# A change to a kernel

A Trainium2 kernel in raw Bass. Each change is traced through the code before it is run; then its result is given, and at the end why.

## The inputs

From the reference program:

~~~python
D_MODEL = 1024
BATCH = 1
SEQ = 256
DEPTH = 1
CHUNK = 64
GM_GROUPS = 8
GM_GROUP_DIM = D_MODEL // GM_GROUPS
GM_WIDTH = GM_GROUPS * GM_GROUP_DIM
GM_BLOCK = 128
DN_HEADS = 8
DN_DK = 128
DN_DV = 128
DN_KEY = DN_HEADS * DN_DK
DN_VAL = DN_HEADS * DN_DV
DN_CONV = 4
MOE_GROUPS = 4
MOE_EXPERTS_PER_GROUP = 8
N_EXPERTS = MOE_GROUPS * MOE_EXPERTS_PER_GROUP
MOE_TOPK = 2
D_EXPERT = D_MODEL // 2
MOE_BLOCK = 128
LN_EPS = 1e-5
RMS_EPS = 1e-6
L2_EPS = 1e-6
DEEPNORM_ALPHA = (2 * DEPTH) ** 0.25
DEEPNORM_BETA = (8 * DEPTH) ** -0.25
IN_SIZES = (2 * GM_WIDTH, 2 * DN_KEY + DN_VAL, DN_VAL, DN_HEADS, DN_HEADS, D_MODEL, D_MODEL)
IN_WIDTH = 2 * GM_WIDTH + 2 * DN_KEY + 2 * DN_VAL + 2 * DN_HEADS + 2 * D_MODEL
DEPTH_2 = 2
EPS = 1e-6
BLOCK = 128
MLA_HEADS = 8
MLA_Q_LORA = 256
MLA_KV_LORA = 128
MLA_NOPE = 64
MLA_ROPE = 32
MLA_V = 64
ROPE_BASE = 10000.0
DIL_HEADS = 8
DIL_HEAD_DIM = 64
DIL_PATTERNS = ((128, 1), (512, 4), (2048, 16))
SWA_Q_HEADS = 16
def setup_inputs(seed=0):
    out = dict(first_inputs(seed))
    for name, value in second_inputs(seed + 1).items():
        if name != "x":
            out[name + "_2"] = value
    return out
def setup_inputs(seed=0):
    import zlib
    import numpy as np
    out = dict(_drawn_inputs(seed))
    spreads = {}
    factors = {'b_in': 8.0,
     'gm_ln_g': 8.0,
     'gm_ln_b': 8.0,
     'gm_b_s': 6.979,
     'dn_norm_w': 8.0,
     'b_rg': 8.0,
     'b_re': 8.0,
     'e_q_norm_2': 7.219,
     'e_kv_norm_2': 4.369,
     'ffn_norm_2': 2.984,
     'o_sinks_2': 3.844}
    for name, (base, spread) in spreads.items():
        noise = np.random.default_rng([zlib.crc32(name.encode()), seed]).standard_normal(out[name].shape)
        drawn = base * np.exp(spread * noise) if base else spread * noise
        out[name] = __import__('jax').numpy.asarray(drawn.astype(out[name].dtype))
    for name, factor in factors.items():
        out[name] = (out[name] * factor).astype(out[name].dtype)
    return out
~~~

## The kernel

This version passes the check below. Parts that the changes do not touch are left out, as marked.

~~~python
from contextlib import ExitStack
import numpy as np
import concourse.bass as bass
from concourse import mybir
F32 = mybir.dt.float32
F16 = mybir.dt.float16
I32 = mybir.dt.int32
U32 = mybir.dt.uint32
F32R = mybir.dt.float32r
ALU = mybir.AluOpType
ACT = mybir.ActivationFunctionType
AX = mybir.AxisListType
P = 128
T = 256
NB = T // P
D = 1024
KD = D // P
# ... lines 18 to 37 left out
NORMS = ("ln_in", "ln1", "ln2", "att0", "ffn0", "att1", "ffn1", "final")
SECTIONS = {"mla": HEADS, "dil": HEADS, "swa": SWA_HEADS}
SLOTS = 6
MIXER_PAIRS = 44
MIXER_SLOTS = 4
SLOT = 4096
PAGES = 13
PAGE = KD * T
# ... lines 46 to 52 stand in the diff
NCOLS = _at
ROWS = {"a_log": 0, "dt_bias": 8, "b_a": 16, "b_b": 24, "b_router": 32, "sinks": 68}
NROWS = 84
HALF = D // 2
CHUNK_SIZE = SLOT // 2
TABLES = ("identity", "ones", "cumulate", "before")
# ... lines 59 to 75 left out
    mult = sum(((dist >= 0) & (dist <= w) & (dist % r == 0)).astype(int) for w, r in ((128, 1), (512, 4), (2048, 16)))
# ... lines 77 to 92 left out
    for part in ("gm_v", "gm_u", "gate_a"):
        items += [(part, 0), (part, 1)]
    items += [("w_pa", 0), ("w_pa", 1)]
    for part in ("dn_k", "dn_q", "dn_v", "dn_z", "gate_b"):
        items += [(part, 0), (part, 1)]
    items += [("w_pb", 0), ("w_pb", 1), ("w_o", 0), ("w_o", 1)]
    before = len(items)
# ... lines 100 to 106 left out
def build(nc, io, out, phases=3):
    items, moe_first = stream_items()
    item_no = {it: n for n, it in enumerate(items)}
    with ExitStack() as ctx:
# ... lines 111 to 120 left out
        def S(name):
            name = shared(name)[0]
            if name not in sems:
                sems[name] = ctx.enter_context(nc.semaphore(name))
            return sems[name]
        def V(name, n):
            return S(name), shared(name)[1] + n
# ... lines 128 to 139 left out
        psum = ctx.enter_context(nc.psum_tensor("psum", [P, 8, BANK], F32))
# ... lines 141 to 146 left out
        def page(n, count=1):
            return pages[:, n * PAGE:(n + count) * PAGE]
        def fm(n):
            return page(n).rearrange("p (k t) -> p k t", t=T)
        def tm(n):
            return page(n).rearrange("p (b d) -> p b d", b=NB)
        def piece(ap, n):
            return ap[:, n % NB, n // NB * HALF:(n // NB + 1) * HALF]
# ... lines 155 to 162 left out
        def col(name, k=0):
            c = COLS[name] + k
            return cols[:, c:c + 1]
# ... lines 166 to 179 left out
        ident, ones = table("identity"), table("ones")
# ... lines 181 to 188 left out
        def bank_of(name, use=0):
            return psum[:, place[name][0], :]
        def await_full(eng, name):
            b, n = place[name]
            eng.wait_ge(full[b], n)
            return psum[:, b, :]
        def evacuated(name):
            return free[place[name][0]], place[name][1]
# ... lines 197 to 201 left out
        NEG_MAX, TOTAL, SINK_EXP = range(3)
        def part(name, start, size):
            return nc.alloc_sbuf_tensor_at(name, [P, size], F32R, offset=pages_at + 4 * start)[:]
# ... lines 205 to 214 left out
        PARTS = (("hi", "hi"), ("hi", "lo"), ("lo", "hi"))
# ... lines 216 to 220 left out
        h_part = {p_: ring_part(f"h_{p_}", (MIXER_SLOTS + 1) * SLOT + n * PAGE, PAGE).rearrange("p (k t) -> p k t", t=T)
                  for n, p_ in enumerate(("hi", "lo"))}
        htm = {p_: part(f"htm_{p_}", n * PAGE, PAGE).rearrange("p (b c) -> p b c", b=NB) for p_, n in (("hi", 1), ("lo", 5))}
        onehot = part("onehot", 8 * PAGE, NB * ASSIGN).rearrange("p (b s) -> p b s", b=NB)
        y_part = {p_: part(f"y_{p_}", 8 * PAGE + n * 2 * HALF, 2 * HALF).rearrange("p (r c) -> p r c", r=2)
                  for n, p_ in enumerate(("hi", "lo"))}
        spots = part("spots", 9 * PAGE + 2 * T, 2 * T).rearrange("p (r t) -> p r t", r=2)
        actT = page(9)[:, 0:2 * T].rearrange("p (r s) -> p r s", r=2)
        slot_table = page(11)[:, 1536:1536 + MAX_PASSES * 64].rearrange("p (c n) -> p c n", c=MAX_PASSES)
        slot_rows = page(11)[:, 1024:1536].rearrange("p (s b n) -> p s b n", s=2, b=NB)
        slot_vals = page(11)[:, 768:1024].rearrange("p (s b n) -> p s b n", s=2, b=NB)
# ... lines 232 to 244 stand in the diff
        X, XT, Y = chunks(5 * PAGE), chunks(9 * PAGE + PAGE // 2), chunks(9 * PAGE)
        LT, mix_t = chunks(12 * PAGE), chunks(12 * PAGE + PAGE // 2)
        G_rows = ab[:, 176:192]
        state = lambda c: page(5)[:, c % 2 * D:(c % 2 + 1) * D].rearrange("p (h d) -> p h d", d=P)
        o_square = lambda r, hh: page(3)[r, hh * BANK:(hh + 1) * BANK]
        o_sums, o_rstd = ab[:, 32:40], ab[:, 40:48]
        rows_of = lambda c: slice(CHUNK * (c % 2), CHUNK * (c % 2) + CHUNK)
# ... lines 252 to 269 left out
            def do(self, ins, name=None):
                if name is None:
                    self.n += 1
                    ins.then_inc(self.sem, 1)
                    self.last = (self.sem, self.n)
                elif name in place:
                    empty(ins, name)
                    self.last = (free[place[name][0]], place[name][1])
                else:
                    own = shared(name)[0]
                    self.counts[own] = self.counts.get(own, 0) + 1
                    ins.then_inc(S(name), 1)
                    self.last = (S(name), self.counts[own])
            def settle(self):
                self.eng.wait_ge(*self.last)
# ... lines 285 to 287 left out
        def _(pe):
            turn = [0]
            def take(name, bank=None):
                if bank is None:
                    bank = PROJ_BANKS[turn[0] % len(PROJ_BANKS)]
                    turn[0] += 1
                if uses[bank]:
                    pe.wait_ge(free[bank], uses[bank])
                uses[bank] += 1
                place[name] = (bank, uses[bank])
                return psum[:, bank, :]
            def give(ins, name):
                ins.then_inc(full[place[name][0]], 1)
# ... lines 301 to 306 left out
            def mm(o, lhsT, rhs, start, stop):
                return pe.matmul(o, lhsT, rhs, start=start, stop=stop, skip_group_check=True)
# ... lines 309 to 328 left out
            def project_split(part, item_names, highs=mix_highs, x=h_part, ready=None, between=None):
                for i, item in enumerate(item_names):
                    for pair in range(2):
                        split_unit(f"{part}{2 * i + pair}", item, pair, highs[pair], x, ready=None if i + pair else ready)
                        if between and pair == 0:
                            between()
# ... lines 335 to 379 left out
            def column_sums(name, src, nblocks, ready=None):
# ... lines 381 to 385 left out
                give(last, name)
            def transposes(name, srcs, bank=None):
                o = take(name, bank)
                for j, s in enumerate(srcs):
                    last = pe.transpose(o[:, j * P:(j + 1) * P], s, ident)
                give(last, name)
# ... lines 392 to 394 left out
                    transposes(f"{nm}_T{i}", [src[:, b, k * P:(k + 1) * P] for k in (2 * i, 2 * i + 1) for b in range(NB)])
            def spread_done(nm):
                def ready(i):
                    b, n = place[f"{nm}_T{i}"]
                    return free[b], n
# ... lines 400 to 418 stand in the diff
            project_split("gate_a", [("gate_a", 0)])
            column_sums("gm_var", fm(4), KD, lambda i: pe.wait_ge(*V("gm_squared", i + 1)))
            project_split("gate_a_", [("gate_a", 1)])
            for b in range(NB):
                for half in range(2):
# ... lines 424 to 430 left out
            for g2 in range(KD // 2):
                o = take(f"spatial{g2}")
# ... lines 433 to 495 left out
            for lv in range(5):
                for g in range(2):
                    if lv:
                        pe.wait_ge(*evacuated(f"Z{lv - 1}_{g}"))
# ... lines 500 to 502 left out
                for g in range(2):
                    pe.wait_ge(*evacuated(f"Y{lv}_{g}"))
                    if lv:
                        pe.wait_ge(*evacuated(f"ZT{lv - 1}_{g}"))
# ... lines 507 to 509 left out
            for g in range(2):
                pe.wait_ge(*evacuated(f"ZT4_{g}"))
# ... lines 512 to 532 left out
            for g in range(2):
                for b in range(2):
                    pe.wait_ge(*evacuated(f"wc{g}_{b}"))
            pe.wait_ge(*V("qd_ready", 1))
            pe.wait_ge(*V("kdec_ready", 1))
            def turn_heads(b):
                for hh in range(2):
                    for c in (2 * b, 2 * b + 1):
                        pe.wait_ge(*evacuated(f"o{c}_{hh}"))
# ... lines 542 to 586 left out
            for b in range(NB):
                for k in range(KD):
                    if b == 0 and k % 2 == 0:
                        pe.wait_ge(*spread_done("ln1")(k // 2))
# ... lines 591 to 694 left out
            with pe.If(most > CAP):
# ... lines 696 to 698 left out
                pe.sem_inc(S("more_y"), 1)
# ... lines 700 to 713 left out
            for n in range(4):
                pe.sem_inc(full[4 + n], 1)
# ... lines 716 to 753 left out
            def ffn(nm, layer):
# ... lines 755 to 760 left out
                def gate_up(j, steps):
# ... lines 762 to 765 left out
                    for half in range(2):
                        for k in range(KD):
                            if j == 0 and half == 0 and k % 2 == 0:
                                pe.wait_ge(*spread_done(nm)(k // 2))
# ... lines 770 to 823 left out
            pe.wait_ge(*evacuated("cqT"))
# ... lines 825 to 832 left out
            pe.wait_ge(*evacuated("ckvT"))
# ... lines 834 to 881 left out
            for k in range(KD):
                if k % 2 == 0:
                    pe.wait_ge(*spread_done("att1")(k // 2))
# ... lines 885 to 918 left out
        def _(act_e):
            st = Steps(act_e, "act_step")
            tables_at = [None]
            def use_tables(name):
                if tables_at[0] != name:
                    tables_at[0] = name
                    if name == "ln_exp":
                        act_e.preload_act_table_set("natural_log_exp_and_others")
                    else:
                        act_e.preload_act_table(name)
            def act(o, i, func, name=None, **kw):
                if func in (ACT.Ln, ACT.Exp):
                    use_tables("ln_exp")
                elif func in (ACT.Silu, ACT.Gelu, ACT.Sigmoid):
                    use_tables(func)
                st.do(act_e.activation(o, i, func, **kw), name)
            def layer_rstd(no):
                use_tables("ln_exp")
                act_e.wait_ge(*V("layer_stats", no + 1))
# ... lines 938 to 945 left out
            def split_high(count):
                while highs[0] < count:
                    item, c, high, _, size = split_pairs[highs[0]]
                    n = item_no[item]
                    act_e.wait_ge(landed[slot_no(n)], 16 * nth_landing(n))
                    if highs[0] >= 2:
                        done = split_pairs[highs[0] - 2][3]
                        if len(done) == 2:
                            act_e.wait_ge(*V(*done))
                        else:
                            await_full(act_e, *done)
                    act_e.activation(high[:, 0:size], slot(n)[:, c * size:(c + 1) * size], ACT.Copy).then_inc(S("w_high"), 1)
                    highs[0] += 1
# ... lines 959 to 961 left out
            def input_high(dst, src, ready, splits={}, blocks=range(4)):
                for i in blocks:
                    if i in splits:
                        split_high(splits[i])
                    act_e.wait_ge(*ready(i))
                    act_e.activation(dst[:, 2 * i:2 * i + 2, :], src[:, 2 * i:2 * i + 2, :], ACT.Copy).then_inc(S("h_high"), 1)
            def evacuate(part, npairs, dst, func, bias, first=0):
                for n in range(npairs):
                    v = await_full(act_e, f"{part}{n}")
                    k = first + 2 * n
                    act(dst[:, k, :], v[:, 0:T], func, bias=col("b_in", bias + k))
                    act(dst[:, k + 1, :], v[:, T:2 * T], func, f"{part}{n}", bias=col("b_in", bias + k + 1))
                    next_high()
            def spread_high(nm, dst, gain=None):
                for i in range(4):
                    v = await_full(act_e, f"{nm}_T{i}")
                    if gain is None:
                        act(dst[:, 2 * i:2 * i + 2, :], v.rearrange("p (k t) -> p k t", k=2), ACT.Copy, "spread_high")
                    else:
# ... lines 981 to 993 stand in the diff
                v = await_full(act_e, f"gm_u{n}")
                for half in range(2):
                    act(fm(5)[:, 2 * n + half, :], v[:, half * T:(half + 1) * T], ACT.Gelu,
                        f"gm_u{n}" if half else None, bias=col("b_in", 2 * n + half))
                next_high()
# ... lines 999 to 1003 left out
            act(page(7)[:, 256:512], v[:, 0:T], ACT.Ln, "gm_var", scale=1.0 / D, bias=col("eps5"))
            st.settle()
            act(page(7)[:, 256:512], page(7)[:, 256:512], ACT.Exp, "gm_rstd", scale=-0.5)
            act_e.wait_ge(*V("ab_ready", 1))
            act(ab[:, 32:48], ab[:, 32:48], ACT.Exp, scale=-1.0)
            act(ab[:, 48:64], ab[:, 48:64], ACT.Exp, scale=-1.0)
# ... lines 1010 to 1024 left out
            def inverse_norm(part, pg):
# ... lines 1026 to 1028 left out
                for q4 in range(4):
                    act_e.wait_ge(*evacuated(f"{part}_ss{q4}"))
# ... lines 1031 to 1038 left out
            for s, (part, pg, first) in enumerate(CONVS):
                for n in range(4):
                    name = f"dn_v_{n - 2}" if part == "dn_v" and n >= 2 else f"{part}{n}"
                    v = await_full(act_e, name)
                    for half in range(2):
# ... lines 1044 to 1046 left out
                        act(stage(at)[:, 4:260], v[:, half * T:(half + 1) * T], ACT.Identity, "staged",
                            bias=col("b_in", 16 + first + 2 * n + half))
                    act_e.wait_ge(*V("staged", at + 1))
                    act_e.sem_inc(free[place[name][0]], 1)
# ... lines 1051 to 1066 left out
            def z_half(part, first):
                for n in range(2):
                    v = await_full(act_e, f"{part}{n}")
                    for half in range(2):
                        k = first + 2 * n + half
                        act(fm(6)[:, k, :], v[:, half * T:(half + 1) * T], ACT.Silu, f"{part}{n}" if half else None,
                            bias=col("b_in", 40 + k))
# ... lines 1074 to 1080 left out
            act_e.sem_inc(S("z_ready"), 1)
# ... lines 1082 to 1086 left out
            act_e.sem_inc(S("tm_ready"), 1)
# ... lines 1088 to 1091 left out
            def gate_half(part, n, first):
                v = await_full(act_e, f"{part}{n}")
                for half in range(2):
                    k = first + 2 * n + half
                    act(fm(9)[:, k, :], v[:, half * T:(half + 1) * T], ACT.Sigmoid, f"{part}{n}" if half else None,
                        bias=col("b_in", 56 + k))
# ... lines 1098 to 1139 left out
            act_e.sem_inc(S("xs_ready"), KD)
# ... lines 1141 to 1146 left out
            def expert_pair(it, last=False):
# ... lines 1148 to 1151 left out
                for r in range(2):
                    act_e.wait_ge(full[2 + r], it * 2 + base[2 + r] + 1)
                    act_e.activation(actT[:, r, :], psum[:, 2 + r, 0:T], ACT.Copy).then_inc(free[2 + r], 1)
# ... lines 1155 to 1166 left out
            with act_e.If(most > CAP):
                act_e.wait_ge(*V("more_split", BUILT))
                with act_e.Fori(0, EXPERTS) as e:
                    for c in range(1, MAX_PASSES):
# ... lines 1171 to 1174 left out
                        act_e.activation(actT[:, 0, :], psum[:, 2, 0:T], ACT.Copy).then_inc(S("more_actT"), 1)
                        act_e.wait_ge(*V("more_y", n + 1))
                        y_high(0, slot_table[:, c, bass.ds(e + EXPERTS, 1)]).then_inc(S("more_high"), 1)
            if phases >= 3:
                act_e.wait_ge(*V("experts_done", 1))
                act_e.dma_start(page(10), io["c_attn"]).then_inc(S("attn_tables"), 16)
# ... lines 1181 to 1196 left out
            def attend(heads, sink, between):
                for i in range(len(heads) + 1):
                    if i < len(heads):
                        sec, n = heads[i]
                        act_e.wait_ge(*V(f"{sec}_max", n + 1))
                        for h2 in range(2):
                            for b, sl in enumerate((slice(0, P), slice(P, SPAN))):
                                e = probs[:, i % 3, h2, sl]
                                total = {} if sec == "dil" else {"accum_out": stats[:, i % 3, TOTAL, h2, b:b + 1]}
                                if sink and h2 + b == 2:
                                    for h3 in range(2):
                                        hd = ROWS["sinks"] + n + HEADS * h3
                                        act(stats[:, i % 3, SINK_EXP, h3, :], stats[:, i % 3, NEG_MAX, h3, :], ACT.Exp,
                                            bias=rows[:, hd:hd + 1])
                                act(e, e, ACT.Exp, f"{sec}_exp" if h2 + b == 2 else None,
                                    bias=stats[:, i % 3, NEG_MAX, h2, b:b + 1], **total)
                    between(i)
                    if i >= 1:
# ... lines 1215 to 1223 left out
                        for h2 in range(2):
                            act_e.sem_inc(free[place[f"{sec}t{n}_{h2}"][0]], 1)
            def gate_up_high(nm, layer, j, steps):
# ... lines 1227 to 1230 left out
                act_e.activation(gu_part["hi"][j % 2], slot(n)[:, 0:gu_size], ACT.Copy).then_inc(S("gu_high"), 1)
            def ffn(nm, layer, next_pairs=None):
                silu_buf = page(2)[:, 1280:2048].rearrange("p (r t) -> p r t", t=T)
                def one(j, steps):
# ... lines 1235 to 1239 left out
                    act_e.activation(down_part["hi"][j % 2], src, ACT.Copy).then_inc(S("down_high"), 1)
# ... lines 1241 to 1272 left out
            def keys_out(n):
                heads_out("kB", n, D)
                st.settle()
                act_e.sem_inc(S("qkB_ready"), 1)
            def values_out(c):
# ... lines 1278 to 1281 left out
                act_e.sem_inc(S("vB_ready"), 1)
            heads_out("qB", 0, 0, DIL_SCALE)
            v = await_full(act_e, "cqT")
            for k in range(2):
                act(page(9)[:, 1024 + k * T:1024 + (k + 1) * T], v[:, k * T:(k + 1) * T], ACT.Identity, "cqT" if k else None,
                    scale=col("q_norm", k))
# ... lines 1288 to 1290 left out
            for n in range(HEADS // 2):
                v = await_full(act_e, f"qA{n}")
                act(fm(2)[0:NOPE, 2 * n:2 * n + 2, :], v[0:NOPE, :].rearrange("p (a t) -> p a t", a=2), ACT.Copy, "qA_nope",
                    scale=MLA_SCALE)
            for h2 in range(HEADS // 2):
# ... lines 1296 to 1299 left out
                act_e.sem_inc(free[place[f"kA{h2}"][0]], 1)
                act_e.sem_inc(S("kA_ready"), 1)
# ... lines 1302 to 1305 left out
            act_e.sem_inc(S("vA_ready"), NB)
# ... lines 1307 to 1330 left out
            gate_up_high("ffn0", 0, 0, LayerSteps(0))
# ... lines 1332 to 1342 left out
            act_e.sem_inc(S("kvS_ready"), 2)
            split_high(MIXER_PAIRS + 15)
            def queries_out(n):
# ... lines 1346 to 1348 left out
                act_e.sem_inc(S("qS_ready"), 1)
# ... lines 1350 to 1369 left out
            gate_up_high("ffn1", 1, 0, LayerSteps(1))
# ... lines 1371 to 1376 left out
        def _(ve):
            st = Steps(ve, "dve_step")
# ... lines 1379 to 1381 left out
            def center(nm, src, dst, small):
# ... lines 1383 to 1385 left out
                for i in range(4):
                    sl = slice(2 * i, 2 * i + 2)
# ... lines 1388 to 1393 left out
            def layer_stats(n, src=None):
                do(ve.bn_stats(bn[:, n % NB, n // NB, :], piece(tm(0), n) if src is None else src))
            def layer_norm(nm, no, gains, banks=None):
                settle()
                for b in range(NB):
                    do(ve.bn_aggr(mean_var[:, b, :], bn[:, b, :, :]))
                settle()
                ve.sem_inc(S("layer_stats"), 1)
                start = st.n
                for n in range(4):
                    h, b = piece(tm(0), n), n % NB
                    src = bank_of(f"{banks}{n}") if banks else h
                    do(ve.scalar_tensor_tensor(h, src, mean_var[:, b, 0:1], piece(gains, n // NB * NB), ALU.subtract, ALU.mult),
                       f"{banks}{n}" if banks else None)
                ve.wait_ge(*V("norm_rstd", no + 1))
                for n in range(4):
                    h, b = piece(tm(0), n), n % NB
                    if banks:
                        ve.wait_ge(*evacuated(f"{banks}{n}"))
                    else:
                        ve.wait_ge(st.sem, start + n + 1)
                    do(ve.scalar_tensor_tensor(h, h, rstd[:, b:b + 1], piece(gains, n // NB * NB + 1), ALU.mult, ALU.add),
                       f"{nm}_tokens")
            highs_seen = [0]
            def spread_low(nm, high, low, gain=None):
                for i in range(4):
                    highs_seen[0] += 1
                    v = await_full(ve, f"{nm}_T{i}")
                    ve.wait_ge(*V("spread_high", highs_seen[0]))
                    if gain is None:
                        sl = slice(2 * i, 2 * i + 2)
                        do(ve.tensor_tensor(low[:, sl, :], v.rearrange("p (k t) -> p k t", k=2), high[:, sl, :], ALU.subtract),
                           f"{nm}_T{i}")
                    else:
                        for k in (2 * i, 2 * i + 1):
                            do(ve.scalar_tensor_tensor(low[:, k, :], v[:, k % 2 * T:(k % 2 + 1) * T], col(gain, k), high[:, k, :],
                                                       ALU.mult, ALU.subtract), f"{nm}_T{i}" if k % 2 else None)
            lows = [0]
            def split_low(count):
                while lows[0] < count:
                    item, c, high, _, size = split_pairs[lows[0]]
                    n = item_no[item]
                    lows[0] += 1
                    sl = slice(c * size, (c + 1) * size)
                    ve.wait_ge(S("w_high"), lows[0])
                    ve.tensor_tensor(slot_low[slot_no(n)][:, sl], slot(n)[:, sl], high[:, 0:size],
                                     ALU.subtract).then_inc(S("w_split"), 1)
            def input_low(no, low, src, high, blocks=range(4)):
                for i in blocks:
                    ve.wait_ge(S("h_high"), 4 * no + i + 1)
                    sl = slice(2 * i, 2 * i + 2)
                    ve.tensor_tensor(low[:, sl, :], src[:, sl, :], high[:, sl, :], ALU.subtract).then_inc(S("h_split"), 1)
            for b in range(NB):
# ... lines 1447 to 1459 stand in the diff
                b_, n_ = place[f"gm_v{n}"]
                ve.wait_ge(free[b_], n_)
# ... lines 1462 to 1467 stand in the diff
            scale_rows("gm", fm(2), fm(2), page(7)[:, 256:512], "gm_g", KD, "gm_scaled")
            ve.wait_ge(*V("ab_exps", 1))
            ab_finish(ve, st, S, ab)
            for b in range(NB):
                for half in range(2):
                    v = await_full(ve, f"gm_t{b}{half}")
                    do(ve.tensor_copy(page(4)[:, b * D + half * 512:b * D + (half + 1) * 512], v), f"gm_t{b}{half}")
            settle()
            ve.sem_inc(S("gm_vtm"), 4)
            split_low(13)
            for n in range(4):
                v = await_full(ve, f"spatial{n}")
                mixed = page(2)[:, n * 512:(n + 1) * 512]
                bias = page(3)[:, (KD + 2 * n) * P:(KD + 2 * n + 2) * P].rearrange("p (g t) -> p g t", g=2)
                do(ve.tensor_tensor(mixed.rearrange("p (g b t) -> p g b t", g=2, b=NB), v.rearrange("p (g b t) -> p g b t", g=2, b=NB),
                                    bc(bias, 2, [P, 2, NB, P]), ALU.add), f"spatial{n}")
                b_, n_ = place[f"gm_u{n}"]
                ve.wait_ge(free[b_], n_)
                ve.wait_ge(*evacuated(f"spatial{n}"))
                do(ve.tensor_tensor(page(5)[:, n * 512:(n + 1) * 512], mixed, page(5)[:, n * 512:(n + 1) * 512], ALU.mult))
            settle()
            ve.sem_inc(S("ya_ready"), 4)
# ... lines 1490 to 1527 left out
            def normed(part, src, inverse):
                for q4 in range(4):
                    ve.wait_ge(*V(f"{part}_inv", q4 + 1))
                    sl = slice(q4 * BANK, (q4 + 1) * BANK)
                    do(ve.tensor_tensor(page(src)[:, sl], page(src)[:, sl], page(inverse)[:, sl], ALU.mult), f"{part}_normed")
            cd = ab[:, 128:160]
            def masked_decays():
# ... lines 1535 to 1542 left out
                for q4 in range(4):
                    ve.wait_ge(*evacuated(f"Gb{q4}"))
# ... lines 1545 to 1561 left out
                    do(ve.tensor_scalar(dst, src[:, 4:260], col("conv", 3 * 24 + CONVS[s][2] + k), None, ALU.mult))
# ... lines 1563 to 1565 left out
                    do(ve.scalar_tensor_tensor(dst, src[:, 1 + j:257 + j], col("conv", j * 24 + CONVS[s][2] + k), dst, ALU.mult, ALU.add),
                       "conv_done" if j == 2 else None)
# ... lines 1568 to 1603 left out
            ve.sem_inc(S("vnew_ready"), 2)
# ... lines 1605 to 1611 left out
            def gate_heads(b):
                for hh in range(2):
                    v = await_full(ve, f"y{b}_{hh}").rearrange("p (h t) -> p h t", t=P)
                    at = lambda n: fm(n)[:, 4 * hh:4 * hh + 4, b * P:(b + 1) * P]
                    do(ve.scalar_tensor_tensor(at(7), v, col("dn_norm"), at(6), ALU.mult, ALU.mult), f"y{b}_{hh}")
                    ve.wait_ge(*evacuated(f"y{b}_{hh}"))
                    ve.sem_inc(S("yb_ready"), 1)
            for c in range(T // CHUNK):
                b, r = c // 2, rows_of(c)
                if c > 0:
                    for hh in range(2):
# ... lines 1623 to 1625 left out
                        ve.wait_ge(*evacuated(f"ws{c}_{hh}"))
                        ve.sem_inc(S("vnew_ready"), 1)
                if c < T // CHUNK - 1:
                    for hh in range(2):
# ... lines 1630 to 1640 left out
                        ve.wait_ge(*evacuated(f"ds{c}_{hh}"))
                        ve.sem_inc(S("state_ready"), 1)
# ... lines 1643 to 1653 left out
            for n in range(4):
                v = await_full(ve, f"w_pb{n}")
                sl = slice(n * BANK, (n + 1) * BANK)
# ... lines 1657 to 1749 left out
            ve.sem_inc(S("starts_ready"), 1)
# ... lines 1751 to 1801 left out
            ve.sem_inc(S("slots_ready"), 1)
# ... lines 1803 to 1808 left out
                return ve.scalar_tensor_tensor(y_part["lo"][:, r, :], psum[:, 2 + r, :], gate, y_part["hi"][:, r, :],
                                               ALU.mult, ALU.subtract)
# ... lines 1811 to 1864 left out
            def attend(heads, sink, between):
                for i in range(len(heads) + 1):
                    if i < len(heads):
                        sec, n, bias, slope = heads[i]
# ... lines 1869 to 1913 left out
            def output(sec, n):
# ... lines 1915 to 1919 left out
                ve.sem_inc(S(f"{sec}_o_ready"), 1)
            def gate_up_low(nm, j, steps):
                steps.step(ve, "gu_high", j)
                ve.tensor_tensor(gu_part["lo"][j % 2], slot(item_no[(nm, 0)] + j)[:, 0:gu_size],
                                 gu_part["hi"][j % 2], ALU.subtract).then_inc(S("gu_split"), 1)
            def ffn(nm, layer, next_pairs=None):
                base = place[nm]
                silu_buf = page(2)[:, 1280:2048].rearrange("p (r t) -> p r t", t=T)
                def one(j, steps):
# ... lines 1929 to 1931 left out
                    ve.tensor_tensor(down_part["lo"][j % 2], slot(item_no[(nm, 0)] + j)[:, gu_size:gu_size + down_size],
                                     down_part["hi"][j % 2], ALU.subtract).then_inc(S("down_split"), 1)
# ... lines 1934 to 1939 left out
                    ve.tensor_copy(hidden_part["hi"][:, j3, :], hidden[:, j3, :]).then_inc(S("hidden_high"), 1)
                    steps.step(ve, "hidden_high", j)
                    ve.tensor_tensor(hidden_part["lo"][:, j3, :], hidden[:, j3, :], hidden_part["hi"][:, j3, :],
                                     ALU.subtract).then_inc(S("hidden_split"), 1)
# ... lines 1944 to 1953 left out
                for n in range(4):
# ... lines 1955 to 1959 left out
                    ve.sem_inc(free[b], 1)
                    ve.sem_inc(S("res"), 1)
            def token_scale(nm, no):
                ve.wait_ge(*V("norm_rstd", no + 1))
# ... lines 1964 to 1966 left out
            def count_piece(n):
                ve.sem_inc(S("res"), 1)
# ... lines 1969 to 1973 left out
            for b in range(NB):
# ... lines 1975 to 1980 left out
                ve.sem_inc(S("lora_tokens"), 1)
# ... lines 1982 to 1992 left out
            ve.sem_inc(S("kA_ready"), 1)
# ... lines 1994 to 2015 left out
            gate_up_low("ffn0", 0, LayerSteps(0))
# ... lines 2017 to 2033 left out
            gate_up_low("ffn1", 0, LayerSteps(1))
# ... lines 2035 to 2039 left out
            ve.wait_ge(*V("norm_rstd", 8))
# ... lines 2041 to 2045 left out
        def _(pool):
# ... lines 2047 to 2060 left out
            for q4 in range(4):
                pool.wait_ge(*evacuated(f"Gb{q4}"))
# ... lines 2063 to 2067 left out
            if phases >= 2:
                for n in range(4):
                    pool.wait_ge(*V("htm_high", n + 1))
                    st.do(pool.tensor_tensor(piece(htm["lo"], n), piece(tm(0), n), piece(htm["hi"], n), ALU.subtract), "htm_low")
# ... lines 2072 to 2089 left out
                with pool.If(most > CAP):
                    pool.sem_inc(S("more_h"), 1)
                    with pool.Fori(0, EXPERTS) as e:
                        start = pool.value_load(starts[0:1, bass.ds(e, 1)], min_val=0, max_val=ASSIGN)
                        for c in range(1, MAX_PASSES):
                            pool.wait_ge(*V("more_h", e * (MAX_PASSES - 1) + c))
                            pool.tensor_copy(xe[:, 0, :, :], xs[:, :, bass.ds(start + c * CAP, CAP)])\
                                .then_inc(S("more_xe"), 1)
        @block.sync
# ... lines 2099 to 2105 stand in the diff
            def source(name, i):
                if name in first_tile:
                    return io["w_in"][first_tile[name] + i]
                if name == "e_in":
                    return io["e_lora"] if i == 0 else io["e_in"][i - 1]
                if name in ("mla_up", "o_kv"):
                    return io[name]
                return io[name][i]
# ... lines 2114 to 2124 left out
            def load(n, name, i):
                await_slot(n)
                src = source(name, i)
                floats = int(np.prod(src.shape[1:]))
                sp.dma_start(slot(n, floats), src).then_inc(landed[slot_no(n)], 16)
# ... lines 2130 to 2135 stand in the diff
                    sp.dma_start(masks[:], io["c_masks"]).then_inc(S("mixer_landed"), 16)
            b_, n_ = place["o3_1"]
            sp.wait_ge(full[b_], n_)
            sp.dma_start(page(10)[:, 0:N_ROUTER], io["router"]).then_inc(S("router_landed"), 16)
            sp.dma_start(page(12), io["ln1"][0:1, :].partition_broadcast(P)).then_inc(S("router_landed"), 16)
            if phases >= 2:
                for r in range(2):
                    for x, name in enumerate(("w1", "w3", "w2")):
                        n = moe_first + 3 * r + x
                        await_slot(n)
                        sp.dma_start(slot(n), io[name][r]).then_inc(landed[slot_no(n)], 16)
                halves_of = lambda src: [src[:, h * PAGE:(h + 1) * PAGE] for h in range(2)]
                b_, n_ = place["router"]
                sp.wait_ge(full[b_], n_)
                sp.dma_start(spare[0][0], io["w1"][2]).then_inc(spare_landed[0], 16)
                sp.wait_ge(*V("ln1_tokens", 4))
                sp.dma_start(spare[3][0], halves_of(io["w1"][3])[0]).then_inc(spare_landed[3], 16)
                b_, n_ = place["xs7"]
                sp.wait_ge(full[b_], n_)
                sp.dma_start(spare[1][0], io["w3"][2]).then_inc(spare_landed[1], 16)
                sp.dma_start(spare[3][1], halves_of(io["w1"][3])[1]).then_inc(spare_landed[3], 16)
# ... lines 2157 to 2188 left out
                sp.dma_start(page(1), io["ln2"][0:1, :].partition_broadcast(P)).then_inc(S("ln2_landed"), 16)
# ... lines 2190 to 2204 left out
            if phases >= 3:
                for n in range(early + MORE, len(items)):
                    load(n, *items[n])
                    if items[n] == ("ffn1", 4):
                        sp.wait_ge(*V("swa_o_ready", SWA_HEADS // 2))
                        sp.dma_start(page(10)[:, 0:D], io["final"][0:1, :].partition_broadcast(P)).then_inc(S("final_landed"), 16)
            if phases == 3:
                for n in range(4):
                    sp.wait_ge(*V("final_tokens", n + 1))
                    b, half = n % NB, n // NB
                    sp.dma_start(out[b * P:(b + 1) * P, half * HALF:(half + 1) * HALF], piece(tm(11), n)).then_inc(S("stored"), 16)
                sp.wait_ge(*V("stored", 16 * 4))
            else:
                sp.wait_ge(*V("ln1_tokens" if phases == 1 else "ln2_tokens", 4))
                sp.dma_start(out.rearrange("(b p) d -> p b d", p=P), tm(0)).then_inc(S("stored"), 16)
                sp.wait_ge(*V("stored", 16))
MLA_SCALE = 1.0 / float(np.sqrt(NOPE + ROPE))
DIL_SCALE = 0.125
def ab_stage(ve, st, S, ab, row, await_full, bc):
# ... lines 2224 to 2229 left out
    st.do(ve.tensor_tensor(view(144), view(144), bc(row("dt_bias", 8), 1, [P, NB, 8]), ALU.add))
# ... lines 2231 to 2234 left out
def ab_finish(ve, st, S, ab):
    st.do(ve.tensor_scalar(ab[:, 32:48], ab[:, 32:48], 1.0, None, ALU.add))
    st.do(ve.scalar_tensor_tensor(ab[:, 144:160], ab[:, 144:160], 0.0, ab[:, 48:64], ALU.max, ALU.add))
# ... lines 2238 to 2241 left out
                                  ALU.mult, ALU.mult), "g_ready")
def lay_out(inputs, tables, iota):
    f = {k: np.asarray(v) for k, v in inputs.items()}
    blocks = lambda v: np.ascontiguousarray(v).reshape(-1, P).T
    b_in = f["b_in"][0]
# ... lines 2247 to 2252 stand in the diff
        blocks(f["dn_norm_w"]), blocks(f["e_q_norm_2"]), blocks(f["e_kv_norm_2"]),
        np.full((P, 1), 1e-5, np.float32), np.full((P, 1), 1e-6, np.float32),
        np.full((P, 1), -0.5 * np.log(float(P)), np.float32),
        np.stack([np.arange(P) + 1, np.arange(P) + P + 1], axis=1).astype(np.float32)], axis=1)
    rows = np.concatenate([f["dn_a_log"][0], f["dn_dt_bias"][0], b_in[ab0:ab0 + 16], f["b_rg"][0], f["b_re"][0],
# ... lines 2258 to 2264 left out
    uq = np.concatenate([uq, swap(uq[:, :, NOPE:])], axis=2).reshape(2, P, D).transpose(1, 0, 2).reshape(P, 2 * D)
    ukv = f["e_w_ukv_2"][0].reshape(MLA_KV, HEADS, 2, NOPE).transpose(0, 2, 1, 3).reshape(MLA_KV, D)
# ... lines 2267 to 2280 left out
    both = lambda g, b: np.concatenate([g, b])[None, :]
# ... lines 2282 to 2297 left out
def kernel(phases=3, **inputs):
# ... lines 2299 to 2301 left out
    arrays, io = {}, {}
    shapes = shape_tables()
    for name, a in {**lay_out(inputs, shapes.pop("c_tables"), shapes.pop("c_iota")), **shapes}.items():
        arrays[f"in_{name}"] = np.ascontiguousarray(a)
        io[name] = nc.dram_tensor(f"in_{name}", a.shape, mybir.dt.from_np(a.dtype), kind="ExternalInput").ap()
# ... lines 2307 to 2310 left out
~~~

## The check

Each version is built for the chip and then run in the instruction-level simulator with its race detector on. The run must end, and the outputs must be finite and agree with the reference within bounds. A version can fail by a data race, a semaphore race, a deadlock, NaN or inf, wrong values, a read of memory that it has not written, or a refusal by the build. The simulator fills memory that was never written with NaN and refuses most reads of bytes that still belong to an earlier tile.

## Change 1, to the kernel above

~~~diff
--- before.py
+++ after.py
@@ -46,7 +46,7 @@
 BANK = 512
 COLS = {}
 _at = 0
-for _name, _n in (("gm_g", 8), ("gm_b", 8), ("att0", 8), ("att1", 8), ("ffn0", 8), ("ffn1", 8), ("b_in", 64), ("conv", 96), ("dn_norm", 1), ("q_norm", 2),
+for _name, _n in (("ln_g", 8), ("ln_b", 8), ("gm_g", 8), ("gm_b", 8), ("att0", 8), ("att1", 8), ("ffn0", 8), ("ffn1", 8), ("b_in", 64), ("conv", 96), ("dn_norm", 1), ("q_norm", 2),
                   ("kv_norm", 1), ("eps5", 1), ("eps6", 1), ("qscale", 1), ("tokno", 2)):
     COLS[_name] = _at
     _at += _n
@@ -232,13 +232,15 @@
         split_pairs = []
         page_high = {n: part(f"w_hi{n}", n * PAGE, PAGE) for n in (1, 3, 4, 5, 6, 7, 11, 12)}
         page_part = {n: part(f"in{n}", n * PAGE, PAGE).rearrange("p (k t) -> p k t", t=T) for n in (1, 2, 3, 4, 8, 9)}
-        wab_part = {p_: part(f"wab_{p_}", PAGE + n * P, P).rearrange("p (k c) -> p k c", k=KD)
+        wab_part = {p_: part(f"wab_{p_}", 9 * PAGE + n * P, P).rearrange("p (k c) -> p k c", k=KD)
                     for n, p_ in enumerate(("hi", "lo"))}
         def chunk_of(ap, c, width=256, size=CHUNK_SIZE):
             return ap[:, c * size:(c + 1) * size].rearrange("p (k c) -> p k c", c=width)
         bn = tiny[:, 0:24].rearrange("p (b h s) -> p b h s", b=NB, h=2)
         mean_var = tiny[:, 24:28].rearrange("p (b s) -> p b s", b=NB)
         squares = tiny[:, 28:32].rearrange("p (h b) -> p h b", h=2)
+        ab_rows = page(8)[0:16, D:D + T]
+        h_in = fm(10)
         rstd, part_mean = tiny[:, 32:34], tiny[:, 34:36]
         exp_rows = page(10, 2)[:, UNITS * CHUNK:UNITS * CHUNK + PAGE]
         decay, mix = chunks(10 * PAGE), chunks(11 * PAGE + PAGE // 2)
@@ -400,19 +402,22 @@
                 return ready
             def split_ready(no):
                 return lambda i: (S("h_split"), 4 * no + i + 1)
-            pe.wait_ge(*V("start_landed", 16 * 3))
+            pe.wait_ge(*V("start_landed", 16 * 2))
             spread("ln_in", tm(0))
             pe.wait_ge(*V("wab_split", 1))
+            o = take("ab_rows", 6)
+            for k in range(KD):
+                if k % 2 == 0:
+                    pe.wait_ge(*spread_done("ln_in")(k // 2))
+                for n, (wp, xp) in enumerate(PARTS):
+                    last = mm(o[0:16, 0:T], wab_part[wp][:, k, :], h_part[xp][:, k, :], k == 0 and n == 0, k == KD - 1 and n == 2)
+            give(last, "ab_rows")
+            project_split("gm_v", [("gm_v", 0), ("gm_v", 1)])
+            pe.wait_ge(*evacuated("ab_rows"))
             o = take("ab", 7)
             for b in range(NB):
-                for k in range(KD):
-                    if b == 0 and k % 2 == 0:
-                        pe.wait_ge(*spread_done("ln_in")(k // 2))
-                    for n, (wp, xp) in enumerate(PARTS):
-                        last = mm(o[:, b * 16:(b + 1) * 16], h_part[xp][:, k, b * P:(b + 1) * P], wab_part[wp][:, k, :],
-                                  k == 0 and n == 0, k == KD - 1 and n == 2)
+                last = mm(o[:, b * 16:(b + 1) * 16], ab_rows[:, b * P:(b + 1) * P], ident[0:16, 0:16], True, True)
             give(last, "ab")
-            project_split("gm_v", [("gm_v", 0), ("gm_v", 1)])
             project_split("gm_u", [("gm_u", 0), ("gm_u", 1)])
             pe.wait_ge(*V("gm_v_ready", 4))
             column_sums("gm_mu", fm(2), KD)
@@ -981,13 +986,15 @@
                         for k in (2 * i, 2 * i + 1):
                             act(dst[:, k, :], v[:, k % 2 * T:(k % 2 + 1) * T], ACT.Identity, "spread_high" if k % 2 else None,
                                 scale=col(gain, k))
-            act_e.wait_ge(*V("start_landed", 16 * 3))
+            use_tables("ln_exp")
+            act_e.wait_ge(*V("start_landed", 16 * 2))
             layer_rstd(0)
-            act_e.wait_ge(*V("start_landed", 16 * 3))
-            act_e.wait_ge(*V("ln_in_tokens", 4))
             act(wab_part["hi"], ab[:, 0:P].rearrange("p (k c) -> p k c", k=KD), ACT.Copy, "wab_high")
-            split_high(1)
-            spread_high("ln_in", h_part["hi"])
+            for i in range(4):
+                v = await_full(act_e, f"ln_in_T{i}")
+                for k in (2 * i, 2 * i + 1):
+                    act(h_part["hi"][:, k, :], v[:, k % 2 * T:(k % 2 + 1) * T], ACT.Identity, "spread_high" if k % 2 else None,
+                        scale=col("ln_g", k), bias=col("ln_b", k))
             split_high(2)
             evacuate("gm_v", 4, fm(2), ACT.Gelu, 8)
             for n in range(4):
@@ -1447,13 +1454,32 @@
                 ve.wait_ge(*V(f"x{b}_landed", 16))
                 for h in range(2):
                     layer_stats(NB * h + b)
-            ve.wait_ge(*V("start_landed", 16 * 3))
-            layer_norm("ln_in", 0, tm(1))
+            settle()
+            for b in range(NB):
+                do(ve.bn_aggr(mean_var[:, b, :], bn[:, b, :, :]))
+            settle()
+            ve.sem_inc(S("layer_stats"), 1)
+            ve.wait_ge(*V("norm_rstd", 1))
+            for n in range(4):
+                do(ve.tensor_scalar(piece(tm(0), n), piece(tm(0), n), mean_var[:, n % NB, 0:1], rstd[:, n % NB:n % NB + 1],
+                                    ALU.subtract, ALU.mult), "ln_in_tokens")
+            ve.wait_ge(*V("start_landed", 16 * 2))
             ve.wait_ge(*V("wab_high", 1))
             do(ve.tensor_tensor(wab_part["lo"], ab[:, 0:P].rearrange("p (k c) -> p k c", k=KD), wab_part["hi"], ALU.subtract),
                "wab_split")
-            spread_low("ln_in", h_part["hi"], h_part["lo"])
+            for i in range(4):
+                highs_seen[0] += 1
+                v = await_full(ve, f"ln_in_T{i}")
+                for k in (2 * i, 2 * i + 1):
+                    do(ve.tensor_scalar(h_in[:, k, :], v[:, k % 2 * T:(k % 2 + 1) * T], col("ln_g", k), col("ln_b", k),
+                                        ALU.mult, ALU.add))
+                settle()
+                ve.wait_ge(*V("spread_high", highs_seen[0]))
+                sl = slice(2 * i, 2 * i + 2)
+                do(ve.tensor_tensor(h_part["lo"][:, sl, :], h_in[:, sl, :], h_part["hi"][:, sl, :], ALU.subtract), f"ln_in_T{i}")
             split_low(2)
+            v = await_full(ve, "ab_rows")
+            do(ve.tensor_copy(ab_rows, v[0:16, 0:T]), "ab_rows")
             ve.wait_ge(*V("mixer_landed", 16 * 3))
             do(ve.memset(page(3)[CHUNK:P, 0:KD * P].rearrange("p (g t) -> p g t", t=P)[:, :, 0:CHUNK], 0.0), "gate_masked")
             for n in range(4):
@@ -1462,6 +1488,14 @@
                 split_low(n + 3)
             ve.sem_inc(S("gm_v_ready"), 4)
             ab_stage(ve, st, S, ab, row, await_full, bc)
+            split_low(8)
+            ve.wait_ge(*V("ln_in_landed", 16))
+            for n in range(4):
+                do(ve.tensor_tensor(piece(tm(0), n), piece(tm(0), n), piece(tm(1), n // NB * NB), ALU.mult))
+            split_low(9)
+            settle()
+            for n in range(4):
+                do(ve.tensor_tensor(piece(tm(0), n), piece(tm(0), n), piece(tm(1), n // NB * NB + 1), ALU.add))
             split_low(10)
             center("gm", fm(2), fm(2), page(7)[:, 0:256])
             split_low(12)
@@ -2099,7 +2133,6 @@
         def _(sp):
             for b in range(NB):
                 sp.dma_start(tm(0)[:, b, :], io["x"][b * P:(b + 1) * P]).then_inc(S(f"x{b}_landed"), 16)
-            sp.dma_start(page(1), io["ln_in"][0:1, :].partition_broadcast(P)).then_inc(S("start_landed"), 16)
             sp.dma_start(consts[:], io["consts"]).then_inc(S("start_landed"), 16)
             sp.dma_start(ab[:, 0:P], io["w_ab"]).then_inc(S("start_landed"), 16)
             first_tile = {"gm_u": 0, "gm_v": 2, "dn_q": 4, "dn_k": 6, "dn_v": 8, "dn_z": 10, "gate_a": 12, "gate_b": 14}
@@ -2130,6 +2163,8 @@
             expert_src = lambda name, e: io[name][bass.ds(e, 1)].rearrange("e p c -> p (e c)")
             for n, (name, i) in enumerate(items[:moe_first]):
                 load(n, name, i)
+                if n == 3:
+                    sp.dma_start(page(1), io["ln_in"][0:1, :].partition_broadcast(P)).then_inc(S("ln_in_landed"), 16)
                 if n == 1:
                     sp.dma_start(page(3)[:, 0:KD * P], io["w_s"]).then_inc(S("mixer_landed"), 16)
                     sp.dma_start(page(3)[:, KD * P:2 * KD * P], io["b_s"][0:1, :].partition_broadcast(P)).then_inc(S("mixer_landed"), 16)
@@ -2247,6 +2282,7 @@
     ab0 = 6 * D
     main = np.concatenate([b_in[:ab0], b_in[ab0 + 16:]])
     cols = np.concatenate([
+        blocks(f["ln_in_g"]), blocks(f["ln_in_b"]),
         blocks(f["gm_ln_g"]), blocks(f["gm_ln_b"]),
         blocks(f["attn_norm_2"][0]), blocks(f["attn_norm_2"][1]), blocks(f["ffn_norm_2"][0]),
         blocks(f["ffn_norm_2"][1]), blocks(main), blocks(f["dn_conv_w"][0]),
~~~

### Trace

1. Hunks in order.
 - `COLS` gains `ln_g`, `ln_b` (16 columns in front).
 - `wab_part` moves from page 1 to page 9; `ab_rows` is page 8, partitions 0 to 15, columns 1024 to 1279; `h_in` is page 10.
 - PE: `start_landed` target drops from 48 to 32; a transposed product `ab_rows` goes into bank 6, then two identity matmuls go into bank 7 after the `gm_v` projections.
 - ACT: table preload first, `ln_in_tokens` wait gone, gain and bias applied while evacuating `ln_in_T*`.
 - DVE: normalization without gains, `h_in` computed from PSUM, `ab_rows` copied out, gains applied to `tm(0)` after `split_low(8)` and `split_low(9)`.
 - SP: the `ln_in` load leaves the start and follows load 3, under `ln_in_landed`.
 - `lay_out`: two blocks put first in `cols`.

2. Does the constant layout agree? `COLS` starts with ln_g at 0, ln_b at 8, gm_g at 16. The host concatenation starts `blocks(f["ln_in_g"]), blocks(f["ln_in_b"])`, each 1024 values giving 8 columns. The order matches, and `NCOLS = _at` follows. Growth is 64 bytes per partition, so no space sum is needed.

3. Semaphore `start_landed`: the remaining increments are consts (16) and w_ab (16), total 32. All shown waits ask for the full 32, so neither DMA can be missed. `ln_in_landed` has one DMA and one wait at 16. `mixer_landed` keeps its count.

4. Layer statistics on DVE: bn_stats, settle, two bn_aggr, settle, `sem_inc(S("layer_stats"), 1)`. ACT holds for start_landed because rstd uses `col("eps5")`, then waits layer_stats 1. DVE waits `norm_rstd` 1 and writes pieces n=0..3 in place, with `mean_var[:, n % NB, 0:1]` and `rstd[:, n % NB:...]`, both [P,1] fp32. Four `ln_in_tokens` increments result, as `layer_norm` gave.

5. The wab split. ACT writes `wab_part["hi"]` on page 9 after start_landed; DVE waits `wab_high` 1, writes lo, increments `wab_split`; PE waits it. The removed `ln_in_tokens` wait protected the gains in page 1, which wab no longer overlaps. The later shown writer of `fm(9)` is `gate_half`, which waits for a full bank that PE gives much later than its reads of wab. That closes.

6. Spread loop, i=0: PE gives `ln_in_T0`; ACT writes h hi for k=0,1 with one `spread_high` increment at k=1; DVE writes `h_in` k=0,1, settles, waits spread_high 1, subtracts, and frees the bank. i=3 uses spread_high 4. `highs_seen` ends at 4 as before, so later spreads keep their targets. Both engines compute `v*g + b`; a rounding difference in ACT's fused form is absorbed since lo is `h_in - hi`.

7. Does the bank conflict? Formerly DVE read v only after `spread_high`. Now `do(ve.tensor_scalar(h_in[:, k, :], v[...` follows `await_full` alone, while ACT reads the same bank. The Trainium skill's PSUM page says two engines on one bank and quadrant collide on the chip, reads against reads included. Both accesses here are reads, so no bytes are disputed; a memory race detector has no write to order. Whether the checker models a read-read collision cannot be settled from the code. This stays open as the main risk. The bank is freed only by DVE's last subtraction, after spread_high, so PE cannot overwrite it under ACT.

8. `ab_rows` matmul: lhsT is [128,16], rhs [128,256], output `o[0:16, 0:T]`, 1 KiB in bank 6. Start is set only at k=0,n=0, and 24 matmuls form one group. The `spread_done` waits at k=0,2,4,6 cover both hi and lo, since DVE frees after spread_high. These also cover the following `gm_v` projection. The bank use is counted by `take`, and DVE frees it through `"ab_rows"` being in `place`.

9. Second product: lhsT `ab_rows[:, b*P:(b+1)*P]` is [16,128], rhs `ident[0:16,0:16]`, output [128,16] at columns b*16. That is the transpose, matching the former layout. Each b starts its own group in one bank; b=1's start clears written bits for b=0 but not its data, and b=0 is already complete. PE waits `evacuated("ab_rows")`, the increment of the copy itself, so SBUF data is written. `ident` arrived with consts.

10. Deadlock around that copy: DVE needs w_high 2 in `split_low(2)`; ACT does `split_high(2)` after its spread, indices 0 and 1 with no product wait. Then DVE awaits ab_rows, which PE gives before any weight. Then gm_v0 needs low 1, already done. The loop `split_low(n + 3)` reaches 6; ab comes after gm_v3, before gm_u; `ab_stage` awaits it. No cycle.

11. New `split_low(8)` and `(9)`: the first items are gm_v and gm_u, eight pairs. Assuming one high per `next_high`, ACT reaches 6 after gm_v, 7 after gm_u0, 9 after gm_u2. High index 8 waits for index 6's product, gm_u2, which needs low 7. DVE supplies it without waiting for the `gm_mu` column sums. `split_low(10)` stood there already, so 9 adds no new dependency.

12. In-place gains on `tm(0)`: PE's transposes read it; DVE passed `await_full` for ln_in_T0..T3, so those reads are over. Gain is `piece(tm(1), n // NB * NB)`, b=0; bias is +1, b=1. For n=3 that gives pieces 2 and 3, half 1 of each. `settle()` between the passes orders multiply before add. Residual use comes much later.

13. Page 1 lifetime: the DMA follows load 3 without a wait, and DVE reads until after `split_low(9)`. Could a weight high be in page 1 then? `page_high` includes 1, and ACT may be at index 10 once index 8's product is done. The list that assigns pages to indices is left out, so this cannot be charged. An input split of ya would wait for `ya_ready`, raised after the DVE reads.

14. Pages 8 and 10: `ab_rows` is written before its PE read and `h_in` is settled before its read. Early users of these pages are in omitted lines; the shown ones (`exp_rows`, `decay`, router) come later.

15. Weighing: no certain fault is found. The riskiest new access is DVE's early read of `ln_in_T*` beside ACT's read, harmless to bytes, with the free gated by `ve.wait_ge(*V("spread_high", highs_seen[0]))`. Second is page 1's longer life. The forecast is a pass, with a race as the alternative.

Verdict before the run: it passes the check (chance of passing: 72 in 100).

### Result

The version failed with a data race.

~~~text
PsumBankConflict: PSUM bank conflict (core 0): Activation READ(psum) and the earlier DVE READ(psum) both use PSUM bank 0, partitions 0-31, and nothing orders them: the earlier instruction is DVE instruction #13 and engine Activation is only synchronized with DVE instructions through #8.
Prior Instruction I-8254 : DVE TensorScalarPtr out=[dt.float32@pages_set+20736:[[26624, 128], [1, 256]]] in=[dt.float32@psum_set+256:[[4096, 128], [1, 256]], dt.float32@consts_set+513:[[829, 128], [1, 1]], dt.float32@consts_set+521:[[829, 128], [1, 1]]] op0=AluOpType.mult reverse0=False op1=AluOpType.add reverse1=False apply_transpose=False is_tensor_scalar_addr=False is_scalar_tensor_tensor=False is_tensor_tensor_scan=False negate_second_output=False  update:S[dve_step]++1
Current Instruction I-6724 : ACT Activation wait:S[bank0_full]>=1 out=[dt.float32r@h_hi_68_set:[[2048, 128], [1, 256]]] in=[dt.float32@psum_set:[[4096, 128], [1, 256]], dt.float32@consts_set+520:[[829, 128], [1, 1]], dt.float32@consts_set+512:[[829, 128], [1, 1]], 0] func=ActivationFunctionType.Identity  update:S[act_step]++1
~~~

## Trying a fix

Step 7 found this: DVE instruction #13, `h_in` for k=1, reads bank 0 while the ACT read of `ln_in_T0` is only synchronized with DVE through #8. The `spread_high` wait must stand before both `tensor_scalar` reads; the final subtraction reads no PSUM.

~~~diff
--- before.py
+++ after.py
@@ -1471,9 +1471,9 @@
                 highs_seen[0] += 1
                 v = await_full(ve, f"ln_in_T{i}")
+                ve.wait_ge(*V("spread_high", highs_seen[0]))
                 for k in (2 * i, 2 * i + 1):
                     do(ve.tensor_scalar(h_in[:, k, :], v[:, k % 2 * T:(k % 2 + 1) * T], col("ln_g", k), col("ln_b", k),
                                         ALU.mult, ALU.add))
                 settle()
-                ve.wait_ge(*V("spread_high", highs_seen[0]))
                 sl = slice(2 * i, 2 * i + 2)
                 do(ve.tensor_tensor(h_part["lo"][:, sl, :], h_in[:, sl, :], h_part["hi"][:, sl, :], ALU.subtract), f"ln_in_T{i}")
~~~

ACT raises `spread_high` at the odd k of each pair, after both of its reads, so DVE's two reads now follow them in all four turns. Counts stay 1 to 4, and ACT needs nothing from DVE inside its loop, so no cycle arises. `settle()` still orders `h_in` before the subtraction. The remaining risk is a hidden second fault: page 1's longer life against a weight high, or early use of pages 8 to 10 in left-out lines. A pass is likelier. Chance of passing: 82 in 100.

The patched version passed the check.

The pass confirms that the missing order of reads was the fault, and the check reports no second one on pages 1, 8, 9 and 10, some of whose users are in left-out lines; the patched version was not run on a chip. The patch cures the fault. It gives up only the overlap of DVE's first computation with ACT's reads of the same bank, which was itself the conflict. Letting ACT wait for DVE's reads instead would be another place.

## Why change 1 failed

Two engines may not access one PSUM bank in one 32-partition quadrant at the same time, whatever columns they touch, and reads against reads count. The Trainium skill's PSUM page gives this rule, and the message reports a breach of it by two reads at different columns of bank 0. Before the change `spread_low` protected these reads: its `spread_high` wait followed `await_full` directly.

On a chip the results would suffer if the two overlap: that page reports error 1004 and mostly wrong data for colliding ScalarE and VectorE readers.

The trace in hindsight. Step 7 found the exact pair, cited the rule with reads against reads included, and kept it open as the main risk. It then discounted the rule because "no bytes are disputed" and a memory race detector "has no write to order"; the checker reports the read-read pair. Step 15's "harmless to bytes" is false, since colliding readers can get wrong data, and its forecast of a pass rested on it.

The printed `spread_low` showed the order to keep. Step 15 is right that the same wait gates the free, but in the changed loop it follows DVE's reads, so it does not separate them from ACT's.

Step 2's "1024 values giving 8 columns" holds; 16 columns of fp32 are 64 bytes. Step 13's worry, page 1's longer life, was left open; the patched version leaves that load where it was and passes.

To carry over. When a second engine gains an access to a PSUM bank, check that a wait on one side or the other orders the two engines' accesses in each shared quadrant, not merely the free of the bank; unordered ScalarE and VectorE reads of one bank and quadrant conflict even on disjoint columns.
